# A change to a kernel

A Trainium2 kernel in raw Bass. Each change is traced through the code before it is run; then its result is given, and at the end why.

## The inputs

From the reference program:

~~~python
D_MODEL = 2048
BATCH = 1
SEQ = 256
DEPTH = 1
DEC_BATCH = 1
DEC_SEQ = 64
PAST_LEN = 512
CHUNK = 64
D_MIX = D_MODEL
GM_WIDTH = D_MIX // 2
GM_HEADS = 8
GM_HEAD_DIM = GM_WIDTH // GM_HEADS
GM_CHUNK = 128
M_WIDTH = D_MIX - GM_WIDTH
M_HEAD_DIM = 64
M_HEADS = M_WIDTH // M_HEAD_DIM
M_GROUPS = 4
M_STATE = 128
M_CONV = 4
CONV_DIM = M_WIDTH + 2 * M_GROUPS * M_STATE
SSD_CHUNK = CHUNK
IN_DIM = 2 * GM_WIDTH + M_WIDTH + CONV_DIM + M_HEADS
SPLITS = (GM_WIDTH, 2 * GM_WIDTH, 2 * GM_WIDTH + M_WIDTH, 2 * GM_WIDTH + M_WIDTH + CONV_DIM)
N_EGROUPS = 4
EXPERTS_PER_GROUP = 4
N_EXPERTS = N_EGROUPS * EXPERTS_PER_GROUP
TOP_K_INNER = 2
D_EXPERT = 512
N_MOD = 6
EPS = 1e-6
kernel_name = "hymba_gmlp_ssd_hmoe_stream_step"
~~~

The reference program's inputs, by name, type and shape:

~~~text
x_prompt: float32 [1, 256, 2048]
x_sample: float32 [1, 64, 2048]
state_ssm: float32 [1, 1, 16, 64, 128]
state_conv: float32 [1, 1, 3, 2048]
c_prompt: float32 [1, 2048]
c_sample: float32 [1, 2048]
norm1_g: float32 [1, 2048]
norm2_g: float32 [1, 2048]
w_ada: float32 [1, 2048, 12288]
b_ada: float32 [1, 12288]
w_in: float32 [1, 2048, 5136]
gm_ln_g: float32 [1, 1024]
gm_ln_b: float32 [1, 1024]
gm_w_s: float32 [1, 8, 128, 128]
gm_b_s: float32 [1, 8, 128]
conv_w: float32 [1, 4, 2048]
conv_b: float32 [1, 2048]
dt_bias: float32 [1, 16]
a_log: float32 [1, 16]
d_skip: float32 [1, 16]
mnorm_g: float32 [1, 1024]
w_out: float32 [1, 2048, 2048]
w_router_group: float32 [1, 2048, 4]
b_router_group: float32 [1, 4]
w_router_expert: float32 [1, 2048, 16]
b_router_expert: float32 [1, 16]
w_gate: float32 [1, 16, 2048, 512]
w_up: float32 [1, 16, 2048, 512]
w_down: float32 [1, 16, 512, 2048]
final_norm_g: float32 [2048]
~~~

## The kernel

This version passes the check below. Parts that the changes do not touch are left out, as marked.

~~~python
from contextlib import ExitStack
import concourse.bass as bass
from concourse import mybir
from concourse.alu_op_type import AluOpType as ALU
F32 = mybir.dt.float32
I32 = mybir.dt.int32
U32 = mybir.dt.uint32
ACT = mybir.ActivationFunctionType
AX = mybir.AxisListType
P = 128
D = 2048
KT = D // P
SEQ, DEC = 256, 64
TOK = SEQ + DEC
NT = [128, 128, 64]
OFF = [0, 128, 256]
STREAM = [0, 0, 1]
# ... lines 18 to 25 left out
N = 512
HALF = N // 2
FE = 512
NE = 16
EPS = 1e-6
# ... lines 31 to 35 left out
        self.eng, self.sem, self.n = eng, sem, 0
# ... lines 37 to 47 left out
def trunk(nc, x_prompt, x_sample, state_ssm, state_conv, c_prompt, c_sample, norm1_g, norm2_g, w_ada, b_ada,
# ... lines 49 to 52 left out
    with ctx:
        def sem(name):
            return ctx.enter_context(nc.semaphore(name))
        TOTAL = 53200
        arena = ctx.enter_context(nc.sbuf_tensor("arena", [P, TOTAL], F32))
        ptr = [0]
        def at(off, *dims):
            size = 1
            for d in dims:
                size *= d
            assert off + size <= TOTAL
            v = arena[:, off:off + size]
            if len(dims) == 2:
                v = v.rearrange("p (a b) -> p a b", a=dims[0])
            if len(dims) == 3:
                v = v.rearrange("p (a b c) -> p a b c", a=dims[0], b=dims[1])
            return v
        def take(*dims):
            size = 1
            for d in dims:
                size *= d
            off = ptr[0]
            ptr[0] += size
            return at(off, *dims)
        SLOT = 4096
        W0, W1, A0, A1, E0, E1 = range(6)
        ptr[0] = 4 * SLOT
        ident, upper, after, before, ones, iota = (take(P) for _ in range(6))
        cT = take(KT, 32)
# ... lines 82 to 90 stand in the diff
        bada = take(6, KT)
        gn = take(2, KT)
        modp = take(2, 2, KT)
        modq = take(4, 2, KT)
        hb = take(3, HEADS)
        dtt, adt = take(3, HEADS), take(3, HEADS)
# ... lines 97 to 103 stand in the diff
        xin = at(R1, 16, CW)
        scm = at(R1 + 16 * CW, 4, P)
        SA = R1 + 6144
        xs, Bt, xdt, xdd, y = at(SA, 1024), at(SA + 1024, 512), at(SA + 1536, 1024), at(SA + 2560, 1024), at(SA + 3584, 1024)
        rows8 = at(SA, D)
        rows16 = at(SA + 2048, P)
        gmraw = at(SA + 2560, 8, P)
        straw = at(SA + 3584, 8, P)
        MX = SA + 4608
        mixT = at(MX, 16, TOK)
        csto = at(MX, D)
        HT = MX + 5120
# ... lines 116 to 120 left out
        sq = at(ZB, D)
        vsq = at(MX, 1024)
        TE = VB + 3072
        TA, EM = at(TE, 2, N), at(TE + 1024, 2, N)
        acc = at(TE, 4, CO)
        lng = at(TE, 2, 1024)
        stT = at(TE + 2048, 2, 1024)
        WT = at(TE + 4096, 8, P)
        END = TE + 5120
        stout = at(SA, 16, P)
# ... lines 131 to 139 stand in the diff
        slot_off = [0, SLOT, 2 * SLOT, 3 * SLOT, EB, EB + SLOT]
        slots_ada = [at(o, 2, D) for o in slot_off]
        slots_w = [at(o, 8, N) for o in slot_off]
        yrow = at(0, 6, D)
        Xe, XeT, Ye = at(HT, D), at(HT + 2048, KT, P), at(HT + 4096, D)
        hid, hidT, sil = at(HT + 6144, N), at(HT + 6656, N), at(HT + 7168, N)
        Pm, slotno = at(HT + 7680, 3, P), at(HT + 8064, P)
        g2b, gfin = at(MX, 2, D), at(SA, D)
        ptr[0] = SA + 2048
        top1, top2, mask, gsel, prod = (take(3, NE) for _ in range(5))
        pay = take(3, COLS, 4)
        lg = take(3, 20)
# ... lines 152 to 159 left out
        PB = [ctx.enter_context(nc.psum_tensor(f"bank{i}", [P, N], F32)) for i in range(8)]
        mod_d = nc.dram_tensor("mod_rows", (4, 2, D), F32).ap()
        modf_d = nc.dram_tensor("mod_final", (4, 2, D), F32).ap()
        h2_d = nc.dram_tensor("h2_rows", (TOK, D), F32).ap()
        ye_d = nc.dram_tensor("expert_rows", (4 * TOK, D // 2), F32).ap()
        slot_in = [sem(f"slot{k}_in") for k in range(6)]
        slot_used = [sem(f"slot{k}_used") for k in range(6)]
        x_in = [sem(f"x{j}_in") for j in range(3)]
        cond_in, rows_in, gmraw_in, straw_in, small_in = map(sem, ("cond_in", "rows_in", "gmraw_in", "straw_in", "small_in"))
        consts, pe_consts, cT_clear, cT_ready = map(sem, ("consts", "pe_consts", "cT_clear", "cT_ready"))
        ssq, var, std, xn = map(sem, ("ssq", "var", "std", "xn"))
        xT, hT_v, hT_s = map(sem, ("xT", "hT_v", "hT_s"))
        rowsT, rows_out, gmT, gm_out_v, stTp, st_out = map(sem, ("rowsT", "rows_out", "gmT", "gm_out_v", "stTp", "st_out"))
        modrow_out, mod_stored, modT, mod_ready, h1_v, h1_s = map(
            sem, ("modrow_out", "mod_stored", "modT", "mod_ready", "h1_v", "h1_s"))
        xin_out, raw_saved, conv_acc, conv_silu, pads = map(sem, ("xin_out", "raw_saved", "conv_acc", "conv_silu", "pads"))
        dtp, dt_read, adt_ready, cum, cum_out, spe = map(sem, ("dtp", "dt_read", "adt_ready", "cum", "cum_out", "spe"))
        cs_t, cs_out, cs_stored = map(sem, ("cs_t", "cs_out", "cs_stored"))
        sa_x, sa_s, xs_out, scm_out, xdt_ready = map(sem, ("sa_x", "sa_s", "xs_out", "scm_out", "xdt_ready"))
        ta_ready, seg, e_out, m_ready, ydiag, yoff, y_read = map(
            sem, ("ta_ready", "seg", "e_out", "m_ready", "ydiag", "yoff", "y_read"))
        dstate, state_new, z_out, y_raw, ysq, yvar, ystd, y_ready, yT, yT_out = map(
            sem, ("dstate", "state_new", "z_out", "y_raw", "ysq", "yvar", "ystd", "y_ready", "yT", "yT_out"))
        so_t, so_out, so_stored = map(sem, ("so_t", "so_out", "so_stored"))
        lng_in, v_out, v_cen, v_sq, v_var, v_std, vn_ready, gmv_stored = map(
            sem, ("lng_in", "v_out", "v_cen", "v_sq", "v_var", "v_std", "vn_ready", "gmv_stored"))
# ... lines 186 to 195 stand in the diff
            sem, ("Pm_ready", "info", "idx_ready", "Xe_in", "XTp", "XeT_v", "XeT_s"))
        sil_out, hid_ready, HTp, hidT_ready, Ye_v, Ye_s, iout_ready, scattered, routed = map(
# ... lines 198 to 205 stand in the diff
                 2: ["sa0"], 3: ["sb0"], 4: ["sc0"], 5: ["sd0"], 7: ["se0"], 8: ["sf0", "sa1"],
                 9: ["sb1"], 10: ["sc1"], 11: ["sd1"], 12: ["se1"], 13: ["sf1", "sa2"],
                 14: ["sb2"], 15: ["sc2"], 16: ["sd2"], 17: ["se2"], 18: ["sf2", "mf", "ln"], 19: ["so"],
                 20: ["gm0"], 21: ["gm1"], 22: ["gm2"], 23: ["gu0"]}
        def pos(c):
            return 4 * (3 - c // 4) + c % 4
        POOL_COLS = 640
        def add_rows(eng, step, j, cols):
            n = NT[j]
            r0, r1, xj = yrow[0:n, 2 * j, cols], yrow[0:n, 2 * j + 1, cols], x1[0:n, j, cols]
# ... lines 216 to 223 left out
        def _(sp):
# ... lines 225 to 227 left out
            def ada(slot, m, k):
                sp.dma_start(slots_ada[slot], w_ada_v[:, 2 * k:2 * k + 2, bass.ds(m * D, D)]).then_inc(slot_in[slot], 16)
            def win(slot, n, half):
                sp.dma_start(slots_w[slot], w_in_v[:, 8 * half:8 * half + 8, bass.ds(col_of(n), N)]).then_inc(slot_in[slot], 16)
            def wout(slot, q, half):
                t0 = 8 if half == 0 else 0
                sp.dma_start(slots_w[slot], w_out_v[:, t0:t0 + 8, q * N:q * N + N]).then_inc(slot_in[slot], 16)
            for k in range(16):
                s = k % 4
                if k >= 4:
                    sp.wait_ge(slot_used[s], k // 4)
# ... lines 239 to 247 left out
            def refill(i, c, last):
# ... lines 249 to 251 left out
                for a, k in ((A0, 2), (A1, 3)):
                    sp.wait_ge(slot_used[a], 5 + 2 * n)
                    ada(a, 2 + i, 4 * c + k)
                sp.wait_ge(slot_used[W1], 5 + n)
                win(W1, n + 1, 1)
                if not last:
                    for a, k in ((A0, 0), (A1, 1)):
                        sp.wait_ge(slot_used[a], 6 + 2 * n)
# ... lines 260 to 265 left out
            sp.wait_ge(slot_used[W0], 13)
            win(W0, 9, 0)
            sp.wait_ge(slot_used[A0], 20)
            wout(A0, 0, 0)
            sp.wait_ge(slot_used[A1], 20)
            wout(A1, 0, 1)
            sp.wait_ge(slot_used[W1], 13)
            win(W1, 9, 1)
            for q, (a, b, na, nb) in enumerate(((W0, W1, 14, 14), (A0, A1, 21, 21), (W0, W1, 15, 15)), 1):
                sp.wait_ge(slot_used[a], na)
                wout(a, q, 0)
                sp.wait_ge(slot_used[b], nb)
                wout(b, q, 1)
            order = [(E0, "g", 0), (E1, "g", 1), (A0, "u", 0), (A1, "u", 1), (W0, "d", 0), (W1, "d", 1)]
            before_moe = {E0: 0, E1: 0, A0: 22, A1: 22, W0: 16, W1: 16}
            sp.wait_ge(gT_out, 6)
            sp.wait_ge(gmv_stored, 16)
            def expert(e, i):
                for s, kind, half in order:
                    if not isinstance(i, int) or before_moe[s]:
# ... lines 286 to 292 stand in the diff
                    else:
                        w = w_gate if kind == "g" else w_up
                        src = w[0, bass.ds(e, 1)].rearrange("e (p t) n -> p (e t) n", t=KT)[:, 8 * half:8 * half + 8, :]
                        dst = slots_w[s]
                    sp.dma_start(dst, src).then_inc(slot_in[s], 16)
            expert(0, 0)
            with sp.Fori(1, NE) as e:
                expert(e, e)
            sp.wait_ge(tables, 1)
            passes = sp.value_load(nit[0:1, 0:1].bitcast(I32), min_val=1, max_val=PASSES)
# ... lines 303 to 306 left out
            sp.wait_ge(routed, 1)
            ye_rows = ye_d.rearrange("(r h) (k n) -> r h k n", h=2, k=2)
            for j in range(3):
                for c in range(2):
                    r = c * TOK + OFF[j]
                    for h in range(2):
                        sp.dma_start(yrow[0:NT[j], 2 * j + c, :].rearrange("q (k h n) -> q h k n", k=2, h=2)[:, h],
                                     ye_rows[r:r + NT[j], h]).then_inc(x_in[j], 16)
            for j in range(3):
                n = NT[j]
                dst = y_prompt[0, OFF[j]:OFF[j] + n, :] if j < 2 else y_sample[0]
                sp.wait_ge(out_ready, j + 1)
                sp.dma_start(dst, x1[0:n, j, :]).then_inc(stored, 16)
            sp.wait_ge(stored, 48)
        @block.gpsimd
        def _(pool):
# ... lines 323 to 335 left out
            for r, src in ((0, conv_w[0]), (4, conv_b), (5, state_conv[0, 0])):
                pool.dma_start(rows8[r:r + src.shape[0], :], src).then_inc(rows_in, 16)
            for r, src in ((0, gm_b_s[0]), (8, mnorm_g[0].rearrange("(c p) -> c p", p=P))):
                pool.dma_start(rows16[r:r + 8, :], src).then_inc(rows_in, 16)
            pool.dma_start(gmraw, gm_w_s[0].rearrange("h t s -> t h s")).then_inc(gmraw_in, 16)
            pool.dma_start(straw, state_ssm[0, 0].rearrange("h p n -> (h p) n").rearrange("(c q) n -> q c n", q=P)).then_inc(straw_in, 16)
            pool.dma_start(bada, b_ada[0].rearrange("(m p t) -> p m t", m=6, t=KT)).then_inc(small_in, 16)
            for k, g in enumerate((norm1_g, norm2_g)):
                pool.dma_start(gn[:, k, :], g[0].rearrange("(p t) -> p t", t=KT)).then_inc(small_in, 16)
# ... lines 345 to 354 stand in the diff
                    pool.wait_ge(xin_out, 8 * i + (k + 2))
                    pool.tensor_copy(cst[:, bass.ds(c, 1), 0:3], xin[:, bass.ds(c, 1), SEQ:SEQ + 3])
                    pool.tensor_copy(cst[:, bass.ds(c, 1), 3:6], xin[:, bass.ds(c, 1), CW - 3:CW]).then_inc(raw_saved, 1)
            pool.wait_ge(cs_out, 4)
            pool.dma_start(conv_prompt[0, 0], csto[0:3, :]).then_inc(cs_stored, 16)
            pool.dma_start(conv_sample[0, 0], csto[3:6, :]).then_inc(cs_stored, 16)
            pool.wait_ge(mod_stored, 128)
            pool.dma_start(modq, mod_d.rearrange("m b (p t) -> p m b t", t=KT)).then_inc(modq_in, 16)
            pool.wait_ge(modf_ready, 1)
            pool.dma_start(modf_d.rearrange("m b (p t) -> p m b t", t=KT), modq).then_inc(modf_stored, 16)
            pool.wait_ge(ydiag, 12)
            pool.dma_start(lng[:, 0, :], gm_ln_g[0].partition_broadcast(P)).then_inc(lng_in, 16)
            pool.dma_start(lng[:, 1, :], gm_ln_b[0].partition_broadcast(P)).then_inc(lng_in, 16)
# ... lines 368 to 371 left out
            pool.wait_ge(modf_stored, 16)
            pool.dma_start(x1[0:P, 0, :], x_prompt[0, 0:P, :]).then_inc(xr_in, 16)
            pool.dma_start(x1[0:P, 1, :], x_prompt[0, P:SEQ, :]).then_inc(xr_in, 16)
            pool.dma_start(x1[0:DEC, 2, :], x_sample[0]).then_inc(xr_in, 16)
            pool.wait_ge(so_stored, 32)
            for b in range(2):
                pool.dma_start(g1b[:, b, :], modf_d[0, b].partition_broadcast(P)).then_inc(g1_in, 16)
            pool.wait_ge(vn_ready, 3)
            pool.dma_start(gm_v_sample[0, 0], v[0:DEC, 2, :]).then_inc(gmv_stored, 16)
            pool.wait_ge(slot_used[W1], 14)
            pool.wait_ge(gm_ready, 6)
# ... lines 383 to 388 stand in the diff
            pool.tensor_tensor(o, o, by_t(a2b[0:DEC, 1, :]), ALU.mult).then_inc(h2_sample, 1)
            pool.wait_ge(h2_sample, 2)
# ... lines 391 to 401 stand in the diff
            def gather(i):
                few = few_of(i)
                def rows(n):
                    pool.sem_inc(indirect_due, 1)
                    pool.indirect_dma_start(out=Xe[0:n], out_offset=None, in_=h2_d,
                                            in_offset=bass.IndirectOffsetOnAxis(ap=iin[0:n].bitcast(U32), axis=0),
# ... lines 408 to 412 left out
            def scatter(i):
                few = few_of(i)
                def rows(dst, src, last):
                    pool.sem_inc(indirect_due, 1)
                    pool.indirect_dma_start(out=dst, out_offset=bass.IndirectOffsetOnAxis(ap=iout.bitcast(U32), axis=0),
                                            in_=src, in_offset=None, bounds_check=last, oob_is_err=False).then_inc(scattered, 16)
                with pool.If(few > 0):
# ... lines 420 to 426 stand in the diff
            gather(0)
            pool.sem_inc(Ye_free, 1)
            pool.wait_ge(tables, 1)
            passes = pool.value_load(nit[0:1, 0:1].bitcast(I32), min_val=1, max_val=PASSES)
# ... lines 431 to 433 left out
            with pool.Fori(0, passes) as p:
                with pool.Fori(0, NE) as e:
# ... lines 436 to 444 left out
                    pool.sem_inc(Ye_free, 1)
            pool.wait_ge(Xe_in, 16 * NE * passes + 32)
            pool.sem_inc(routed, 1)
            pool.wait_ge(tail_in, 48)
            for j in range(3):
                pool.wait_ge(x_in[j], 80)
                add_rows(pool, step, j, slice(0, POOL_COLS)).then_inc(xf_pool, 1)
            pool.wait_ge(cs_stored, 32)
        @block.scalar
        def _(act):
            act.sem_inc(modrow_out, 1)
            act.sem_inc(xin_out, 1)
            for b, src in enumerate((c_prompt, c_sample)):
                act.dma_start(craw[:, b, :], src[0].rearrange("(p t) -> p t", t=KT)).then_inc(cond_in, 16)
# ... lines 459 to 517 left out
            def evac(n):
                act.wait_ge(slot_used[W1], 5 + n)
                half = (col_of(n) // N) % 2
                for i, (j, r, p0, c0, w) in enumerate(((0, P, 0, 0, N), (1, P, 0, 0, N), (2, DEC, 0, 0, HALF), (2, DEC, DEC, HALF, HALF))):
                    src = PB[j][p0:p0 + r, 0:w]
                    cols = slice(half * N + c0, half * N + c0 + w)
                    if n < 6:
                        act.activation(z[0:r, j, cols], src, ACT.Silu).then_inc(z_out, 1)
                    elif n < 8:
                        act.activation(v[0:r, j, cols], src, ACT.Gelu_apprx_tanh,
                                       accum_out=st[0:r, 16 + 4 * half + i:17 + 4 * half + i]).then_inc(v_out, 1)
# ... lines 529 to 541 left out
            def hook(name):
# ... lines 543 to 569 left out
                elif kind == "se":
                    act.wait_ge(y_raw, j + 1)
                    for g in range(4):
                        act.activation(xs[0:n, g * SEQ:g * SEQ + SEQ], y[0:n, g * SEQ:g * SEQ + SEQ], ACT.Square,
                                       accum_out=st[0:n, 36 + g:37 + g]).then_inc(ysq, 1)
                    act.wait_ge(yvar, j + 1)
                    act.activation(st[0:n, 44:48], st[0:n, 40:44], ACT.Sqrt).then_inc(ystd, 1)
                elif kind == "sf":
                    act.wait_ge(yT, j + 1)
                    for c in range(8):
                        act.activation(mixT[:, 8 + c, OFF[j]:OFF[j] + n], PB[3 + c // 4][:, P * (c % 4):P * (c % 4) + n],
                                       ACT.Copy, scale=bsm[:, 8 + c:9 + c]).then_inc(yT_out, 1)
                elif name == "so":
                    for k in range(4):
                        act.wait_ge(so_t, k + 1)
                        act.activation(stout[:, 4 * k:4 * k + 4, :], PB[3 + k][:, :].rearrange("p (c n) -> p c n", c=4), ACT.Copy).then_inc(so_out, 1)
                elif name == "ln":
                    vnorm()
                elif kind == "gu":
                    for t in range(3):
                        act.wait_ge(gT, 3 * j + t + 1)
                        act.activation(mixT[:, 4 - 4 * j:8 - 4 * j, OFF[t]:OFF[t] + NT[t]],
                                       PB[3 + t][:, :].rearrange("p (c l) -> p c l", c=4)[:, :, 0:NT[t]], ACT.Copy).then_inc(gT_out, 1)
            act.wait_ge(dt_abs, 1)
            act.activation(spq, spz, ACT.Exp, scale=-1.0).then_inc(spe, 1)
            for n in range(4, 10):
                for quarter in range(4):
                    if quarter == 3:
                        evac(n)
                        if n in (5, 7):
                            if n == 5:
                                act.wait_ge(mod_stored, 64)
                            modrow_move((n + 3) // 2, (n - 5) // 2, 4 + 2 * (n + 1))
# ... lines 603 to 637 stand in the diff
            def xt_out(i):
                for k in (1, 3):
                    act.wait_ge(XTp, 4 * i + (k + 1))
                    act.activation(XeT[:, 4 * k:4 * k + 4, :], PB[2 + k][:, :].rearrange("p (c l) -> p c l", c=4), ACT.Copy).then_inc(XeT_s, 1)
            xt_out(0)
            act.wait_ge(tables, 1)
            passes = act.value_load(nit[0:1, 0:1].bitcast(I32), min_val=1, max_val=PASSES)
            act.sem_inc(Ye_s, 1)
            with act.Fori(0, passes) as p:
                with act.Fori(0, NE) as e:
                    i = NE * p + e
                    act.wait_ge(slot_used[E1], i + 1)
                    act.activation(sil, PB[0][:, :], ACT.Silu).then_inc(sil_out, 1)
                    xt_out(i + 1)
                    act.wait_ge(slot_used[W1], i + 17)
                    act.wait_ge(Ye_free, i + 1)
                    for k in (1, 3):
                        act.activation(Ye[:, k * N:k * N + N], PB[2 + k][:, :], ACT.Copy).then_inc(Ye_s, 1)
            for j in range(3):
# ... lines 657 to 659 left out
                act.activation(yrow[0:n, 2 * j + 1, :], x1[0:n, j, :], ACT.Square, accum_out=st[0:n, 80 + j:81 + j]).then_inc(fsq, 1)
                act.wait_ge(fvar, j + 1)
                act.activation(st[0:n, 86 + j:87 + j], st[0:n, 83 + j:84 + j], ACT.Sqrt).then_inc(fstd, 1)
        @block.tensor
        def _(pe):
            mm, tr = nc.tensor.matmul, nc.tensor.transpose
            def arrived(slot, uses):
                pe.wait_ge(slot_in[slot], 16 * uses)
# ... lines 668 to 673 left out
            def tiles(banks, xT_, t, w, start, stop):
                for j in range(2):
                    mm(banks[j][:, :], lhsT=xT_[:, t, OFF[j]:OFF[j] + P], rhs=w, start=start, stop=stop)
                for k in range(2):
                    last = mm(banks[2][DEC * k:DEC * k + DEC, 0:HALF], lhsT=xT_[:, t, SEQ:TOK], rhs=w[:, HALF * k:HALF * k + HALF],
                              start=start, stop=stop)
                return last
# ... lines 681 to 868 left out
            for n in range(4, 10):
# ... lines 870 to 877 left out
                for quarter in range(4):
                    slot, half = (W0, W1)[quarter // 2], quarter // 2
                    if quarter % 2 == 0:
                        arrived(slot, 5 + n)
                    for t in range(4 * quarter, 4 * quarter + 4):
                        last = tiles(PB[0:3], hT, t, slots_w[slot][:, t % 8, :], t == 0, t == KT - 1)
                    if quarter % 2:
                        last.then_inc(slot_used[slot], 1)
                        if n < 8:
                            if n % 2 == 0 and half == 0:
                                pe.wait_ge(modrow_out, n // 2 + 3)
                                pe.wait_ge(dt_read, 1)
                            for a, slot_a in ((0, A0), (1, A1)):
                                arrived(slot_a, 2 * n + 5 + half)
                                ada(slot_a, 8 * (n % 2) + 4 * half + 2 * a)
# ... lines 893 to 937 stand in the diff
                    mm(PB[6][:, 16 * j:16 * j + 16], lhsT=before if k == j else ones, rhs=mask[:, k, :], start=(k == 0), stop=(k == j))
            for k in range(3):
                last = mm(PB[6][:, 48:64], lhsT=ones, rhs=mask[:, k, :], start=(k == 0), stop=(k == 2))
            last.then_inc(rankp, 1)
            def slot_info(i, e):
                pe.wait_ge(Pm_ready, i + 1)
                for j in range(3):
                    last = mm(PB[7][:, 0:4], lhsT=Pm[:, j, :], rhs=pay[:, j, bass.ds(e, 1), :] if not isinstance(e, int) else pay[:, j, e, :],
# ... lines 946 to 954 left out
            def expert(i, few):
                for bank, s0, s1, base in ((0, E0, E1, 1), (1, A0, A1, 23)):
                    for slot, t0 in ((s0, 0), (s1, 8)):
# ... lines 958 to 966 left out
                        last.then_inc(slot_used[slot], 1)
# ... lines 968 to 1008 left out
        def _(dve):
            V = nc.vector
            step = Steps(dve, dve_step)
            def col(k, n=1, r=P):
                return st[0:r, k:k + n]
            V.memset(cT, 0.0).then_inc(cT_clear, 1)
            V.memset(st, 1.0).then_inc(cT_clear, 1)
# ... lines 1016 to 1019 left out
            V.tensor_scalar(col(3, 3), col(0, 3), 1.0 / D, EPS, ALU.mult, ALU.add).then_inc(var, 1)
            dve.wait_ge(std, 1)
            step(V.reciprocal(col(9, 3), col(6, 3)))
            for j in range(3):
                n = NT[j]
                V.tensor_scalar(x[0:n, j, :], x[0:n, j, :], col(9 + j, 1, n), None, ALU.mult).then_inc(xn, 1)
# ... lines 1026 to 1031 left out
            V.tensor_scalar(st[:, 95:96], bsm[:, 0:1], 1.0, None, ALU.mult).then_inc(rows_out, 1)
            dve.wait_ge(consts, 3)
            for k in range(2):
                dve.wait_ge(gmT, k + 1)
                V.tensor_tensor(WT[:, 4 * k:4 * k + 4, :], PB[1 + k][:, :].rearrange("p (h t) -> p h t", h=4),
                                upper.unsqueeze(1).to_broadcast([P, 4, P]), ALU.mult).then_inc(gm_out_v, 1)
            dve.wait_ge(xT, 16)
# ... lines 1039 to 1046 stand in the diff
                                     bada[:, k:k + 1, :].to_broadcast([P, 2, KT]), ALU.add))
            V.scalar_tensor_tensor(modp[:, 1], modp[:, 1], 1.0, gn[:, 0:1, :].to_broadcast([P, 2, KT]), ALU.add, ALU.mult).then_inc(mod_ready, 2)
            dve.wait_ge(mod_ready, 2)
            dve.wait_ge(hT_s, 8)
            for t in range(KT):
                if t % 3 == 2:
                    continue
                for b, (o, n) in enumerate(((0, SEQ), (SEQ, DEC))):
# ... lines 1055 to 1078 left out
            V.scalar_tensor_tensor(spz, dtt, -1.0, dtt, ALU.mult, ALU.max).then_inc(dt_abs, 1)
# ... lines 1080 to 1109 left out
            def hook(name):
# ... lines 1111 to 1175 left out
                elif name == "ln":
# ... lines 1177 to 1181 left out
                    for t in range(3):
                        r = NT[t]
                        V.tensor_scalar(v[0:r, t, :], v[0:r, t, :], col(60 + t, 1, r), None, ALU.add).then_inc(v_cen, 1)
                    dve.wait_ge(v_sq, 3)
                    V.tensor_scalar(col(66, 3), col(63, 3), 1.0 / GMW, EPS, ALU.mult, ALU.add).then_inc(v_var, 1)
# ... lines 1187 to 1193 left out
                elif kind == "gm":
# ... lines 1195 to 1197 left out
                    for k in range(2):
                        V.tensor_tensor(v[0:n, j, N * k:N * k + N].rearrange("p (h d) -> p h d", h=4),
                                        PB[3 + 2 * (j % 2) + k][0:n, :].rearrange("p (h d) -> p h d", h=4),
                                        bsm[0:n, 4 * k:4 * k + 4].unsqueeze(2).to_broadcast([n, 4, P]), ALU.add).then_inc(mix_read, 1)
                elif kind == "gu":
                    o = N * (1 - j)
                    dve.wait_ge(mix_read, 6)
                    for t in range(3):
                        r = NT[t]
                        dve.wait_ge(u_out, 4 * j + t + 1 + t // 2)
                        V.tensor_tensor(v[0:r, t, o:o + N], v[0:r, t, o:o + N], z[0:r, t, o:o + N], ALU.mult).then_inc(gm_ready, 1)
            for n in range(4, 10):
                for quarter in range(4):
                    for name in HOOKS.get(4 * (n - 4) + quarter, []):
# ... lines 1212 to 1272 stand in the diff
            def first_max(out, vals, m):
                step(V.tensor_tensor(eq, vals, c4(m), ALU.is_equal))
                step(V.tensor_tensor(eq, eq, w4, ALU.mult))
                step(V.tensor_reduce(rt[:, :, 7:8], eq, AX.X, ALU.max))
                step(V.tensor_tensor(out, eq, c4(rt[:, :, 7:8]), ALU.is_equal))
            gl, el = lg[:, :, 0:4], lg[:, :, 4:20]
            step(V.tensor_reduce(rt[:, :, 0:1], gl, AX.X, ALU.max))
            V.tensor_tensor(gw, gl, c4(rt[:, :, 0:1]), ALU.subtract).then_inc(gexp_in, 1)
# ... lines 1281 to 1292 left out
            V.tensor_tensor(rt[:, :, 1:2], rt[:, :, 5:6], rt[:, :, 4:5], ALU.subtract).then_inc(gexp_in, 1)
# ... lines 1294 to 1334 left out
                dve.wait_ge(info, i + 1)
                V.scalar_tensor_tensor(itab[:, one(i)], PB[7][:, 1:2], out_mul[:, one(i)], out_add[:, one(i)], ALU.mult, ALU.add)
                V.tensor_copy(gtab[:, one(i)], PB[7][:, 2:3])
                V.tensor_scalar(iin.bitcast(U32), PB[7][:, 0:1], float(OOB), None, ALU.add).then_inc(idx_ready, 1)
            payload(0)
            dve.wait_ge(rankp, 1)
            rank(0)
            slot_tables(slice(0, NE))
            pick(0)
            indices(0)
            for p in range(1, PASSES):
                payload(p)
                rank(p)
            slot_tables(slice(NE, COLS))
            step(V.tensor_reduce(rt[:, 0, 0:1], PB[6][:, 48:64], AX.X, ALU.max))
            step(V.tensor_scalar(rt[:, 0, 1:2], rt[:, 0, 0:1], float(2 * P), 1.0, ALU.is_gt, ALU.add))
# ... lines 1351 to 1362 left out
            dve.sem_inc(Ye_v, 1)
            dve.sem_inc(hid_ready, 1)
            with dve.Fori(0, passes) as p:
                with dve.Fori(0, NE) as e:
                    i = NE * p + e
                    dve.wait_ge(slot_used[A1], i + 23)
# ... lines 1369 to 1375 left out
                    dve.wait_ge(Ye_free, i + 1)
                    V.tensor_copy(iout.bitcast(U32), itab[:, one(i)]).then_inc(iout_ready, 1)
                    dve.wait_ge(slot_used[W1], i + 17)
# ... lines 1379 to 1416 left out
~~~

## The check

Each version is built for the chip and then run in the instruction-level simulator with its race detector on. The run must end, and the outputs must be finite and agree with the reference within bounds. A version can fail by a data race, a semaphore race, a deadlock, NaN or inf, wrong values, a read of memory that it has not written, or a refusal by the build. The simulator fills memory that was never written with NaN and refuses most reads of bytes that still belong to an earlier tile.

## Change 1, to the kernel above

~~~diff
--- before.py
+++ after.py
@@ -82,9 +82,10 @@
         craw = take(2, KT)
         modrow = take(2, N)
         wdt = take(KT, HEADS)
-        wr = take(KT, 20)
+        wr = take(2, KT, 20)
         tok = take(3)
-        wrg, wre = take(KT, 4), take(KT, 16)
+        mod2 = take(2, 2, KT)
+        br_raw, wr_sum = take(20), take(40)
         cwT = take(16, 8)
         cst = take(16, 6)
         bsm = take(16)
@@ -97,7 +98,7 @@
         spz, spq, spp = take(3, HEADS), take(3, HEADS), take(3, HEADS)
         edc = take(3, 3, HEADS)
         st = take(96)
-        br = take(20)
+        br = take(2, 20)
         small_end = ptr[0]
         R1 = ptr[0]
         x = at(R1, 3, D)
@@ -131,9 +132,10 @@
         x1 = at(R1, 3, D)
         g1b = at(SA, 2, D)
         sq4 = at(SA + 4096, N)
-        h2T = mixT
+        x1T = [modrow[:, 1, :].rearrange("p (c l) -> p c l", c=4)] * 3
+        x1T_last = [at(MX + N * j, 4, P) for j in range(3)]
         s2b, a2b = at(HT, 2, D), at(HT + 4096, 2, D)
-        h2p = [at(SA, D), at(SA + 2048, D), at(SLOT, D)]
+        h2p = [at(SA, D), at(MX + 2048, D), at(SLOT, D)]
         tmp = modrow[:, 0, :]
         EB = VB
         assert EB + 2 * SLOT == END
@@ -186,10 +188,10 @@
         mixp, mix_read, u_out, gm_ready, gT, gT_out = map(sem, ("mixp", "mix_read", "u_out", "gm_ready", "gT", "gT_out"))
         modq_in, modf_ready, modf_stored, g1_in, s2_in, xr_in = map(
             sem, ("modq_in", "modf_ready", "modf_stored", "g1_in", "s2_in", "xr_in"))
-        outp_read, x1_ready, ssq2, var2, std2, rstd2, h2_ready, h2_sample, tab_clear = map(
-            sem, ("outp_read", "x1_ready", "ssq2", "var2", "std2", "rstd2", "h2_ready", "h2_sample", "tab_clear"))
+        outp_read, x1_ready, ssq2, rstd2, h2_ready, h2_sample, cleared = map(
+            sem, ("outp_read", "x1_ready", "ssq2", "rstd2", "h2_ready", "h2_sample", "cleared"))
         h2_stored = [sem(f"h2_stored{j}") for j in range(3)]
-        h2Tp, h2T_v, h2T_s, lgp = map(sem, ("h2Tp", "h2T_v", "h2T_s", "lgp"))
+        mod2_in, mod2T, wr_prod, wr_ready, x1Tp, x1T_out, lgp = map(sem, ("mod2_in", "mod2T", "wr_prod", "wr_ready", "x1Tp", "x1T_out", "lgp"))
         gexp, gexp_in, mask_ready, rankp, tables, xf_ready, xf_pool = map(
             sem, ("gexp", "gexp_in", "mask_ready", "rankp", "tables", "xf_ready", "xf_pool"))
         Pm_ready, info, idx_ready, Xe_in, XTp, XeT_v, XeT_s = map(
@@ -198,8 +200,8 @@
             sem, ("sil_out", "hid_ready", "HTp", "hidT_ready", "Ye_v", "Ye_s", "iout_ready", "scattered", "routed"))
         tail_in, fsq, fvar, fstd, out_ready, stored = map(
             sem, ("tail_in", "fsq", "fvar", "fstd", "out_ready", "stored"))
-        a_ready, dt_abs, Xe_clear, indirect_due, Ye_free = map(
-            sem, ("a_ready", "dt_abs", "Xe_clear", "indirect_due", "Ye_free"))
+        a_ready, dt_abs, indirect_due, Ye_free = map(
+            sem, ("a_ready", "dt_abs", "indirect_due", "Ye_free"))
         dve_step, pool_step, iota_int, slotno_ready = map(sem, ("dve_step", "pool_step", "iota_int", "slotno_ready"))
         block = ctx.enter_context(nc.Block())
         HOOKS = {0: ["dt", "cs"], 1: ["cum"],
@@ -286,7 +288,6 @@
                         sp.wait_ge(slot_used[s], i + before_moe[s])
                     if isinstance(i, int) and s == W1:
                         sp.wait_ge(h2_stored[2], 16)
-                        sp.wait_ge(h2Tp, 12)
                     if kind == "d":
                         src = w_down[0, bass.ds(e, 1)].rearrange("e (t p) n -> p (e t) n", p=P)[:, 2 * half:2 * half + 2, :]
                         dst = slots_ada[s]
@@ -345,10 +346,10 @@
             for k, g in enumerate((dt_bias, a_log, d_skip)):
                 pool.dma_start(hb[:, k, :], g[0].partition_broadcast(P)).then_inc(small_in, 16)
             pool.dma_start(wdt, w_in[0].rearrange("(p t) n -> p t n", t=KT)[:, :, DT0:DT0 + HEADS]).then_inc(small_in, 16)
-            pool.dma_start(wrg, w_router_group[0].rearrange("(p t) n -> p t n", t=KT)).then_inc(small_in, 16)
-            pool.dma_start(wre, w_router_expert[0].rearrange("(p t) n -> p t n", t=KT)).then_inc(small_in, 16)
-            pool.dma_start(br[:, 0:4], b_router_group[0].partition_broadcast(P)).then_inc(small_in, 16)
-            pool.dma_start(br[:, 4:20], b_router_expert[0].partition_broadcast(P)).then_inc(small_in, 16)
+            pool.dma_start(wr[:, 0, :, 0:4], w_router_group[0].rearrange("(t p) n -> p t n", p=P)).then_inc(small_in, 16)
+            pool.dma_start(wr[:, 0, :, 4:20], w_router_expert[0].rearrange("(t p) n -> p t n", p=P)).then_inc(small_in, 16)
+            pool.dma_start(br_raw[:, 0:4], b_router_group[0].partition_broadcast(P)).then_inc(small_in, 16)
+            pool.dma_start(br_raw[:, 4:20], b_router_expert[0].partition_broadcast(P)).then_inc(small_in, 16)
             with pool.Fori(0, 2) as i:
                 for k in range(8):
                     c = 8 * i + k
@@ -383,6 +384,9 @@
             for b in range(2):
                 pool.dma_start(s2b[:, b, :], modf_d[1, b].partition_broadcast(P)).then_inc(s2_in, 16)
                 pool.dma_start(a2b[:, b, :], modf_d[2, b].partition_broadcast(P)).then_inc(s2_in, 16)
+            pool.wait_ge(x1_ready, 12)
+            pool.wait_ge(ssq2, 12)
+            pool.memset(arena[:, SA + 2048:MX], 0.0).then_inc(cleared, 1)
             pool.wait_ge(s2_in, 64)
             pool.wait_ge(h2_sample, 1)
             o = by_t(h2p[2][0:DEC], out=True)
@@ -391,11 +395,8 @@
             pool.tensor_tensor(o, o, by_t(s2b[0:DEC, 1, :]), ALU.add).then_inc(h2_sample, 1)
             pool.wait_ge(h2_sample, 3)
             pool.dma_start(h2_d[SEQ:TOK, :], h2p[2][0:DEC]).then_inc(h2_stored[2], 16)
-            pool.wait_ge(h2_stored[1], 16)
-            pool.wait_ge(h2Tp, 8)
-            pool.memset(arena[:, SA + 2048:MX], 0.0).then_inc(tab_clear, 1)
             pool.wait_ge(h2_ready, 2)
-            pool.memset(Xe, 0.0).then_inc(Xe_clear, 1)
+            pool.memset(Xe, 0.0).then_inc(cleared, 1)
             last_row, last_result, last_half = pool.to_reg(TOK - 1), pool.to_reg(2 * TOK - 1), pool.to_reg(4 * TOK - 1)
             def few_of(i):
                 return pool.value_load(small_pe[0:1, slice(i, i + 1) if isinstance(i, int) else bass.ds(i, 1)].bitcast(I32), min_val=0, max_val=1)
@@ -420,7 +421,7 @@
                     rows(ye_d, Ye[:, 0:1024], last_half)
                 with pool.Else():
                     rows(ye_d.rearrange("(r h) n -> r (h n)", h=2), Ye, last_result)
-            pool.wait_ge(Xe_clear, 1)
+            pool.wait_ge(cleared, 2)
             for k in range(3):
                 pool.wait_ge(h2_stored[k], 16)
             pool.wait_ge(idx_ready, 1)
@@ -603,35 +604,38 @@
                     for name in HOOKS.get(4 * (n - 4) + quarter, []):
                         hook(name)
             hook("gu1")
-            act.sem_inc(ssq2, 1)
-            with act.Fori(0, 2) as i:
-                for c in range(2):
-                    for j in range(3):
-                        n = NT[j]
-                        act.wait_ge(x1_ready, 6 * i + (3 * c + j + 1))
-                        act.wait_ge(ssq2, 6 * i + (3 * c + j + 1))
-                        act.activation(sq4[0:n], x1[0:n, j, bass.ds(1024 * i + N * c, N)], ACT.Square,
-                                       accum_out=st[0:n, bass.ds(6 * i + (3 * c + j), 1)]).then_inc(ssq2, 1)
-            act.wait_ge(var2, 1)
-            act.activation(st[:, 6:9], st[:, 3:6], ACT.Sqrt).then_inc(std2, 1)
+            act.wait_ge(modf_stored, 16)
+            act.wait_ge(mod_stored, 128)
+            act.dma_start(tmp[0:4 * KT, 0:P], modf_d[1:3].rearrange("m b (t p) -> (m b t) p", p=P)).then_inc(mod2_in, 16)
+            for q in range(4):
+                for j in range(3):
+                    k, n = 3 * q + j, NT[j]
+                    if q:
+                        act.wait_ge(x1Tp, k - 2)
+                        if k > 3:
+                            act.wait_ge(lgp, k - 3)
+                        act.activation(x1T[j][:, :, 0:n], PB[3][:, :].rearrange("p (c l) -> p c l", c=4)[:, :, 0:n], ACT.Copy).then_inc(x1T_out, 1)
+                for j in range(3):
+                    k, n = 3 * q + j, NT[j]
+                    act.wait_ge(x1_ready, k + 1)
+                    if k:
+                        act.wait_ge(ssq2, k)
+                    act.activation(sq4[0:n], x1[0:n, j, N * q:N * q + N], ACT.Square, accum_out=st[0:n, k:k + 1]).then_inc(ssq2, 1)
+            act.wait_ge(var, 2)
+            act.activation(st[:, 6:9], st[:, 3:6], ACT.Sqrt).then_inc(std, 1)
             act.wait_ge(slot_used[W1], 16)
             act.wait_ge(rstd2, 1)
             act.activation(by_t(h2p[2][0:DEC], out=True), by_t(x1[0:DEC, 2, :]), ACT.Copy, scale=st[0:DEC, 11:12]).then_inc(h2_sample, 1)
-            for k in range(3 * 4):
-                if k in (0, 4):
-                    act.wait_ge(h2_ready, k // 4 + 1)
-                    act.dma_start(h2_d[OFF[k // 4]:OFF[k // 4] + P, :], h2p[k // 4]).then_inc(h2_stored[k // 4], 16)
-                if k % 2:
-                    j, q = k // 4, k % 4
-                    act.wait_ge(h2Tp, k + 1)
-                    act.activation(h2T[:, 4 * q:4 * q + 4, OFF[j]:OFF[j] + NT[j]],
-                                   PB[k % 4][:, :].rearrange("p (c l) -> p c l", c=4)[:, :, 0:NT[j]], ACT.Copy).then_inc(h2T_s, 1)
+            for j in range(2):
+                act.wait_ge(h2_ready, j + 1)
+                act.dma_start(h2_d[OFF[j]:OFF[j] + P, :], h2p[j]).then_inc(h2_stored[j], 16)
             act.wait_ge(gexp_in, 1)
             act.activation(gw, gw, ACT.Exp).then_inc(gexp, 1)
             act.wait_ge(gexp_in, 2)
             act.activation(rt[:, :, 2:3], rt[:, :, 1:2], ACT.Exp).then_inc(gexp, 1)
-            act.wait_ge(gexp_in, 2)
+            act.wait_ge(lgp, 12)
             act.wait_ge(h2_stored[0], 16)
+            act.wait_ge(h2_stored[1], 16)
             for b in range(2):
                 act.dma_start(g2b[:, b, :], modf_d[3, b].partition_broadcast(P)).then_inc(tail_in, 16)
             act.dma_start(gfin, final_norm_g.partition_broadcast(P)).then_inc(tail_in, 16)
@@ -893,45 +897,53 @@
                     for name in HOOKS.get(4 * (n - 4) + quarter, []):
                         hook(name)
             hook("gu1")
+            def transpose_x1(q, j):
+                k, n = 3 * q + j, NT[j]
+                pe.wait_ge(x1_ready, k + 1)
+                if q < 3 and k:
+                    pe.wait_ge(x1T_out, k)
+                bank = PB[3] if q < 3 else PB[j]
+                for c in range(4):
+                    last = tr(bank[:, P * c:P * c + n], x1[0:n, j, N * q + P * c:N * q + P * c + P], ident[0:n, 0:n])
+                last.then_inc(x1Tp, 1)
+            def logits(q, j):
+                k, n = 3 * q + j, NT[j]
+                pe.wait_ge(x1T_out, k + 1)
+                if k == 0:
+                    pe.wait_ge(wr_ready, 1)
+                src = x1T[j] if q < 3 else x1T_last[j]
+                for c in range(4):
+                    t = 4 * q + c
+                    last = mm(PB[7][0:n, 32 * k:32 * k + 20], lhsT=src[:, c, 0:n], rhs=wr[:, STREAM[j], t, :], start=(c == 0), stop=(c == 3))
+                last.then_inc(lgp, 1)
             pe.wait_ge(u_out, 8)
             pe.wait_ge(yT_out, 24)
-            with pe.Fori(0, 2) as i:
-                for c, (sa, sb, na, nb) in enumerate(((A0, A1, 21, 21), (W0, W1, 15, 15))):
-                    pe.wait_ge(outp_read, 6 * i + (3 * c + 1))
-                    for half, slot, uses in ((0, sa, na), (1, sb, nb)):
-                        arrived(slot, i + uses)
-                        if half == 1 or c == 1:
-                            pe.wait_ge(gT_out, 6)
-                        for k, t in enumerate(range(8, 16) if half == 0 else (4, 5, 6, 7, 0, 1, 2, 3)):
-                            last = tiles(PB[4 * c:4 * c + 3], mixT, t, slots_w[slot][:, t % 8, :], half == 0 and k == 0, half == 1 and k == 7)
-                        last.then_inc(slot_used[slot], 1)
-            def logits(j):
-                pe.wait_ge(h2T_v, 2 * j + 2)
-                pe.wait_ge(h2T_s, 2 * j + 2)
-                for t in range(KT):
-                    last = mm(PB[7][0:NT[j], 32 * j:32 * j + 20], lhsT=h2T[:, t, OFF[j]:OFF[j] + NT[j]], rhs=wr[:, t, :],
-                              start=(t == 0), stop=(t == KT - 1))
-                last.then_inc(lgp, 1)
-            for k in range(12):
-                j, q = k // 4, k % 4
-                n = NT[j]
-                if q == 0:
-                    if j < 2:
-                        pe.wait_ge(h2_ready, j + 1)
-                    else:
-                        pe.wait_ge(h2_sample, 3)
-                if k == 0:
-                    pe.wait_ge(outp_read, 16)
-                if k >= 4:
-                    pe.wait_ge((h2T_v, h2T_s)[k % 2], (k - 4) // 2 + 1)
-                for c in range(4):
-                    t = 4 * q + c
-                    last = tr(PB[k % 4][:, P * c:P * c + n], h2p[j][0:n, P * t:P * t + P], ident[0:n, 0:n])
-                last.then_inc(h2Tp, 1)
-                if k == 7:
-                    logits(0)
-                    logits(1)
-            logits(2)
+            for q, (sa, sb, uses) in enumerate(((A0, A1, 21), (W0, W1, 15), (A0, A1, 22), (W0, W1, 16))):
+                if q > 1:
+                    pe.wait_ge(outp_read, 3 * q - 3)
+                for half, slot in ((0, sa), (1, sb)):
+                    arrived(slot, uses)
+                    if half == 1 or q:
+                        pe.wait_ge(gT_out, 6)
+                    for k, t in enumerate(range(8, 16) if half == 0 else (4, 5, 6, 7, 0, 1, 2, 3)):
+                        last = tiles(PB[4 * (q % 2):4 * (q % 2) + 3], mixT, t, slots_w[slot][:, t % 8, :], half == 0 and k == 0, half == 1 and k == 7)
+                        if k == 7:
+                            last.then_inc(slot_used[slot], 1)
+                        if q == 0 and half == 1 and k == 3:
+                            pe.wait_ge(mod2_in, 16)
+                            tr(PB[3][:, 0:64], tmp[0:4 * KT, 0:P], ident[0:4 * KT, 0:4 * KT]).then_inc(mod2T, 1)
+                        if q == 0 and half == 1 and k == 6:
+                            pe.wait_ge(wr_prod, 1)
+                            mm(PB[3][:, 0:40], lhsT=ones, rhs=wr_sum, start=True, stop=True).then_inc(mod2T, 1)
+                        if q and 8 * half + k in (4, 7, 10):
+                            j = (8 * half + k - 4) // 3
+                            transpose_x1(q - 1, j)
+                        if q and 8 * half + k in (6, 9, 12):
+                            logits(q - 1, (8 * half + k - 6) // 3)
+            for j in range(3):
+                transpose_x1(3, j)
+            for j in range(3):
+                logits(3, j)
             pe.wait_ge(mask_ready, 1)
             for j in range(3):
                 for k in range(j + 1):
@@ -1039,8 +1051,6 @@
             step(V.memset(xin[:, :, 0:3], 0.0))
             V.tensor_copy(xin[:, :, 3 + SEQ:6 + SEQ], cwT[:, :, 5:8]).then_inc(pads, 1)
             dve.wait_ge(small_in, 176)
-            V.tensor_copy(wr[:, :, 0:4], wrg)
-            V.tensor_copy(wr[:, :, 4:20], wre)
             dve.wait_ge(modT, 1)
             for k in range(2):
                 step(V.tensor_tensor(modp[:, k], PB[6][:, 384 + 32 * k:416 + 32 * k].rearrange("p (t b) -> p b t", b=2),
@@ -1212,61 +1222,68 @@
                         hook(name)
             hook("gu1")
             dve.wait_ge(mod_stored, 128)
-            V.memset(tmp, 0.0).then_inc(outp_read, 4)
-            dve.wait_ge(outp_read, 4)
+            dve.wait_ge(mod2T, 1)
+            step(V.tensor_copy(mod2.rearrange("p m b t -> p (m b t)"), PB[3][:, 0:64]))
+            dve.wait_ge(small_in, 176)
+            prod20 = tmp[:, 0:320].rearrange("p (t e) -> p t e", e=20)
+            for b in range(2):
+                step(V.tensor_tensor(prod20, wr[:, 0], mod2[:, 0, b, :].unsqueeze(2).to_broadcast([P, KT, 20]), ALU.mult))
+                last = V.tensor_reduce(wr_sum[:, 20 * b:20 * b + 20].unsqueeze(2), tmp[:, 0:320].rearrange("p (t e) -> p e t", e=20), AX.X, ALU.add)
+                if b == 0:
+                    step(last)
+            last.then_inc(wr_prod, 1)
+            dve.wait_ge(wr_prod, 1)
+            step(V.tensor_tensor(wr[:, 1], wr[:, 0], mod2[:, 1, 1, :].unsqueeze(2).to_broadcast([P, KT, 20]), ALU.mult))
+            V.tensor_tensor(wr[:, 0], wr[:, 0], mod2[:, 1, 0, :].unsqueeze(2).to_broadcast([P, KT, 20]), ALU.mult).then_inc(wr_ready, 1)
+            dve.wait_ge(mod2T, 2)
+            step(V.tensor_tensor(br, PB[3][:, 0:40].rearrange("p (b e) -> p b e", b=2), br_raw.unsqueeze(1).to_broadcast([P, 2, 20]), ALU.add))
             dve.wait_ge(g1_in, 32)
             dve.wait_ge(xr_in, 48)
-            with dve.Fori(0, 2) as i:
-                for c, slot in enumerate((A1, W1)):
-                    dve.wait_ge(slot_used[slot], i + (21, 15)[c])
-                    for j in range(3):
-                        n = NT[j]
-                        cols = bass.ds(1024 * i + N * c, N)
-                        k = 6 * i + (3 * c + j + 5)
-                        if j < 2:
-                            last = V.tensor_tensor(tmp, PB[4 * c + j][:, :], g1b[:, 0, cols], ALU.mult)
-                        else:
-                            for h in range(2):
-                                q = slice(DEC * h, DEC * h + DEC)
-                                last = V.tensor_tensor(tmp[0:n, HALF * h:HALF * h + HALF], PB[4 * c + j][q, 0:HALF],
-                                                       g1b[q, 1, bass.ds(1024 * i + (N * c + HALF * h), HALF)], ALU.mult)
-                        last.then_inc(outp_read, 1)
-                        dve.wait_ge(outp_read, k)
-                        V.tensor_tensor(x1[0:n, j, cols], x1[0:n, j, cols], tmp[0:n], ALU.add).then_inc(x1_ready, 1)
-                        dve.wait_ge(x1_ready, 6 * i + (3 * c + j + 1))
-            dve.wait_ge(ssq2, 13)
+            for q, (slot, used) in enumerate(((A1, 21), (W1, 15), (A1, 22), (W1, 16))):
+                dve.wait_ge(slot_used[slot], used)
+                for j in range(3):
+                    k, n = 3 * q + j, NT[j]
+                    bank, cols = PB[4 * (q % 2) + j], slice(N * q, N * q + N)
+                    if j < 2:
+                        last = V.tensor_tensor(tmp, bank[:, :], g1b[:, 0, cols], ALU.mult)
+                    else:
+                        for h in range(2):
+                            r, c0 = slice(DEC * h, DEC * h + DEC), HALF * h
+                            last = V.tensor_tensor(tmp[0:n, c0:c0 + HALF], bank[r, 0:HALF], g1b[r, 1, N * q + c0:N * q + c0 + HALF], ALU.mult)
+                    last.then_inc(outp_read, 1)
+                    dve.wait_ge(outp_read, k + 1)
+                    V.tensor_tensor(x1[0:n, j, cols], x1[0:n, j, cols], tmp[0:n], ALU.add).then_inc(x1_ready, 1)
+                    dve.wait_ge(x1_ready, k + 1)
+            for j in range(3):
+                dve.wait_ge(x1Tp, 10 + j)
+                V.tensor_copy(x1T_last[j][:, :, 0:NT[j]], PB[j][:, :].rearrange("p (c l) -> p c l", c=4)[:, :, 0:NT[j]]).then_inc(x1T_out, 1)
+            dve.wait_ge(ssq2, 12)
             V.tensor_tensor(col(0, 3), col(0, 3), col(3, 3), ALU.add)
             step(V.tensor_tensor(col(6, 3), col(6, 3), col(9, 3), ALU.add))
             step(V.tensor_tensor(col(0, 3), col(0, 3), col(6, 3), ALU.add))
-            V.tensor_scalar(col(3, 3), col(0, 3), 1.0 / D, EPS, ALU.mult, ALU.add).then_inc(var2, 1)
-            dve.wait_ge(std2, 1)
+            V.tensor_scalar(col(3, 3), col(0, 3), 1.0 / D, EPS, ALU.mult, ALU.add).then_inc(var, 1)
+            dve.wait_ge(std, 2)
             V.reciprocal(col(9, 3), col(6, 3)).then_inc(rstd2, 1)
             dve.wait_ge(rstd2, 1)
             dve.wait_ge(s2_in, 64)
-            def h2_out(k):
-                j, q = k // 4, k % 4
-                dve.wait_ge(h2Tp, k + 1)
-                V.tensor_copy(h2T[:, 4 * q:4 * q + 4, OFF[j]:OFF[j] + NT[j]],
-                              PB[k % 4][:, :].rearrange("p (c l) -> p c l", c=4)[:, :, 0:NT[j]]).then_inc(h2T_v, 1)
             for j in range(2):
                 o = by_t(h2p[j], out=True)
                 step(V.scalar_tensor_tensor(o, by_t(x1[:, j, :]), col(9 + j), by_t(a2b[:, 0, :]), ALU.mult, ALU.mult))
                 V.tensor_tensor(o, o, by_t(s2b[:, 0, :]), ALU.add).then_inc(h2_ready, 1)
-                if j:
-                    h2_out(0)
-                    h2_out(2)
-            for k in (4, 6, 8, 10):
-                h2_out(k)
-            dve.wait_ge(tab_clear, 1)
+            dve.wait_ge(cleared, 1)
             V.tensor_scalar(tokm, tok, 1.0, -float(OOB), ALU.mult, ALU.add)
             V.tensor_scalar(hi, tok[:, 0:1], 63.5, None, ALU.is_gt)
             V.tensor_scalar(fold, iota, 63.5, -64.0, ALU.is_gt, ALU.mult)
             step(V.memset(rk, -1.0))
             for k in range(3):
                 V.tensor_scalar(w4[:, k, :], iota[:, 0:4], -1.0, 4.0, ALU.mult, ALU.add)
-            dve.wait_ge(lgp, 3)
+            dve.wait_ge(lgp, 12)
+            by_chunk = PB[7][:, 0:384].rearrange("p (q j e) -> p j e q", q=4, j=3)[:, :, 0:20, :]
+            V.tensor_reduce(lg[:, 0:2, :].unsqueeze(3), by_chunk[:, 0:2], AX.X, ALU.add)
+            step(V.tensor_reduce(lg[0:DEC, 2, :].unsqueeze(2), by_chunk[0:DEC, 2], AX.X, ALU.add))
             for j in range(3):
-                last = V.tensor_tensor(lg[0:NT[j], j, :], PB[7][0:NT[j], 32 * j:32 * j + 20], br[0:NT[j], :], ALU.add)
+                last = V.scalar_tensor_tensor(lg[0:NT[j], j, :], lg[0:NT[j], j, :], col(9 + j, 1, NT[j]), br[0:NT[j], STREAM[j], :],
+                                              ALU.mult, ALU.add)
             step(last)
             def c4(a):
                 return a.to_broadcast([P, 3, 4])
~~~

### Trace

1. The hunks, in order.
   - Allocations: `wr` becomes (2,KT,20), `wrg` and `wre` go, `mod2`, `br_raw` and `wr_sum` come, `br` doubles.
   - Aliases: `x1T` in `modrow[:, 1]`, `x1T_last` at MX, `h2p[1]` from SA+2048 to MX+2048.
   - Semaphores: seven go, seven come (`cleared`, `mod2_in`, `mod2T`, `wr_prod`, `wr_ready`, `x1Tp`, `x1T_out`). `var` and `std` are reused.
   - sp: `h2Tp` wait removed.
   - pool: router weights in (t p) layout, the table memset moved earlier, both memsets on `cleared`.
   - act: mod2 DMA, x1T copies, squares unrolled.
   - pe: projection unrolled, with x1 transposes (bank 3, then 0..2) and logits (bank 7) interleaved.
   - dve: folded router weights, bias, last x1T copies, a reduce over PB[7].

2. Space. Slots 16384, six constants 768, cT 512, craw 32, modrow 1024, wdt 256 give 18976. wr 640, tok 3, mod2 64, raw and sum 60 give 19743. cwT, cst and bsm add 240; bada..adt add 464; spz..spp 144, edc 144, st 96, br 40, so R1 = 20871. SA = 27015, MX = 31623, HT = 36743. `VB` is defined in left-out lines; `slotno` ends at HT+8192, and VB there gives 44935 and END = VB+8192 = 53127 words. That is 212508 bytes against 212800 in `TOTAL`, 292 bytes spare. The growth is 144 words. It fits on that layout.

3. Small loads. Is `small_in` 176 still right? bada 1, gn 2, hb 3, wdt 1, router 4 make 11 DMAs, 176. DVE waits for 176 before using `wr` and `br_raw`. Each router row is a contiguous run of 4 or 16 words, so the last dim stays contiguous.

4. mod2. Act waits `modf_stored` 16 and `mod_stored` 128, so the DRAM rows exist and the stores out of `modrow` have landed. `modf_d[1:3]` as (m b t) p is 64 rows of 128; all are written, then `mod2_in` 16. PE transposes `tmp[0:64,0:128]` into PB[3][:,0:64] after the half-1 `gT_out` 6 wait, so act's earlier bank-3 reads are over, and DVE's earlier `mix_read` reads precede `gm_ready`. DVE waits `mod2T` 1, copies, and only then overwrites `tmp` with `prod20`.

5. Weights. mod2[:,m,b,t] on partition p is channel 128t+p. The new `wr` is (t p), and the transposes take x1 columns 128t..128t+127 in natural order, so the layouts agree. `wr[:, 1]` is computed from `wr[:, 0]` with a step before `wr[:, 0]` is scaled in place; `wr_ready` follows. `wr_sum` holds per-partition sums of weight times shift; both halves are done at `wr_prod` 1. PE's ones matmul after that wait sums over partitions into PB[3][:,0:40]. Its write follows DVE's stepped copy of PB[3]. The result plus `br_raw` is `br`. Algebraically rstd·(x1·a2·w) + shift·w + b is the old logit.

6. Could the removed `outp_read` start wait leave banks exposed? q=0 writes PB[0..2]: `u_out` 8 covers evac 8 and 9. q=1 writes PB[4..6] after `gT_out` 6, which follows `gm_ready` and hence all `mix_read`. q=2 waits `outp_read` 3, q=3 waits 6: products k=0..2 and 3..5. Closed. Slot uses are A 21, W 15, A 22, W 16, matching sp's loads, and DVE waits for the same counts.

7. Bank 3 and x1T, first trip. In q=1, step 4, transpose k=0 waits `x1_ready` 1; DVE's `br` read of PB[3] is stepped before that. `x1Tp` becomes 1, act copies, `x1T_out` 1, logits 0 wait for 1 and `wr_ready`, `lgp` 1. k=1 waits `x1T_out` 1, act copy 1 waits `x1Tp` 2 and `lgp` 1 (loop k=4: k-2=2, k-3=1), so the single buffer is free. Middle, k=5: transpose waits `x1T_out` 5, act at loop k=8 waits `x1Tp` 6 and `lgp` 5. Last act copy, m=8: `x1Tp` 9, `lgp` 8. All hold.

8. Does `x1T_out` mix two engines unsafely? Act gives 1..9, DVE 10..12. DVE waits `x1Tp` 10; PE issues that transpose only after logits 8 waited for `x1T_out` 9. The writers are ordered. Transpose k=9 goes to PB[0] after `x1_ready` 10, beyond the q=2 reads; k=10 and 11 likewise.

9. Deadlock. Act does squares q=0 (needs `x1_ready` 3, fed by A1=21) before copies 0..2, while PE waits in q=1. From PE, DVE's q=0 work needs only q=0 matmuls plus `mod2T` 2, given inside q=0, before A1=21 is needed. In q=2 PE waits `x1T_out` 4; act first needs `x1_ready` 6, fed by W1=15, already issued by PE. The same for q=3 with 22. No cycle.

10. Removed memset of `tmp`: j=0,1 write all of it, and j=2 writes and reads rows 0..63. `outp_read` k+1 and `x1_ready` k+1 run 1..12 without the old offset.

11. Table memset SA+2048..MX covers g1b's second half and `sq4`. `x1_ready` 12 ends the g1b reads, `ssq2` 12 ends the squares. Neither `h2p[0]` (SA..SA+2048) nor `h2p[1]` (MX+2048..MX+4096) overlaps it. The `Xe` memset keeps `h2_ready` 2 for its overlap with `s2b`.

12. Can `cleared` 1 be met by the Xe memset? Both are on pool; the Trainium skill's PSUM page calls GpSimd's queue strict FIFO, though its GPSIMD page warns that cores may overlap across consecutive instructions. An instruction completes when all eight cores are done, and each core runs its share in order, so the first completes no later than the second. Pool also waits in between for other work. Closed.

13. MX reuse. `x1T_last` at MX..MX+1536 and `h2p[1]` are written after `x1Tp` 10, past all mixT matmuls. The `g2b` DMA over MX..MX+4096 waits `lgp` 12 and `h2_stored[1]` 16; `gfin` waits `h2_stored[0]`. PE no longer reads `h2p[2]`, so sp's `h2_stored[2]` wait suffices for W1.

14. Statistics. st columns k=0..11 are summed in four groups of three; `var` goes 1→2 and `std` 1→2 in the printed lines. `rstd2` precedes the use of col 9+j.

15. Logits. Column 32k = 96q+32j fits the view (q j e). Each four-matmul group starts and stops before another group opens in bank 7, so a later bit clear leaves its data. The reduce takes [P,2,20,4] and [64,20,4], VectorE reading PSUM. Rows 64..127 of lg[:,2] stay zero from the memset, awaited through `cleared` 1. PB[7] is reused only after `Pm_ready`, and PB[6] after `mask_ready`.

16. The riskiest new access is the single `x1T` buffer shared by three tiles, closed by `act.wait_ge(lgp, k - 3)` and `pe.wait_ge(x1T_out, k + 1)`. What remains is the thin arena margin, left-out uses of the reused semaphores, and rounding near routing ties. The forecast is a pass.

Verdict before the run: it passes the check (chance of passing: 84 in 100).

### Result

The version failed with a data race.

~~~text
RaceCondition: Single-core race (core 0)
WRITE(arena) without proper synchronization with prior op READ(arena) which is Pool instruction #83, but this WRITE is only synchronized with Pool instructions through #82.
Prior Instruction I-711 :  PL TensorTensor wait:S[h2_sample]>=1 out=[dt.float32@arena_set+4096:[[53200, 64], [1, 128], [128, 16]]] in=[dt.float32@arena_set+4096:[[53200, 64], [1, 128], [128, 16]], dt.float32@arena_set+42887:[[53200, 64], [1, 2048]]] op=AluOpType.mult  update:S[h2_sample]++1
Current Instruction I-5073 : DVE TensorScalarPtr wait:S[dve_step]>=157 out=[dt.float32@arena_set+44807:[[53200, 128], [1, 128]]] in=[dt.float32@arena_set+30550:[[53200, 128], [1, 128]], dt.float32@arena_set+30345:[[53200, 128], [1, 1]], dt.float32@arena_set+17024:[[53200, 128], [1, 128]]] op0=AluOpType.mult reverse0=False op1=AluOpType.add reverse1=False apply_transpose=False is_tensor_scalar_addr=False is_scalar_tensor_tensor=True is_tensor_tensor_scan=False negate_second_output=False  update:S[slotno_ready]++1
~~~

## Trying a fix

The message names Pool's read in I-711 (Pool #83) and DVE's write in I-5073. I-711 multiplies by `a2b[0:DEC, 1, :]`: HT = 36743, so words HT+6144 = 42887 to 44934. I-5073 writes `slotno`, HT+8064 = 44807 to 44934. DVE is ordered only through Pool #82, evidently the table memset. Change 1 moved that memset ahead of Pool's sample arithmetic, so `dve.wait_ge(cleared, 1)` no longer covers it, as `tab_clear` did. `Pm`, HT+7680 to HT+8064, overlaps the same vector. DVE needs a wait that follows #83 and precedes both uses. The `Xe` memset comes after `pool.wait_ge(h2_sample, 3)`, so waiting for `cleared` 2 supplies it, counts both increments and keeps the early table memset.

~~~diff
--- before.py
+++ after.py
@@ -1271,5 +1271,5 @@
                 step(V.scalar_tensor_tensor(o, by_t(x1[:, j, :]), col(9 + j), by_t(a2b[:, 0, :]), ALU.mult, ALU.mult))
                 V.tensor_tensor(o, o, by_t(s2b[:, 0, :]), ALU.add).then_inc(h2_ready, 1)
-            dve.wait_ge(cleared, 1)
+            dve.wait_ge(cleared, 2)
             V.tensor_scalar(tokm, tok, 1.0, -float(OOB), ALU.mult, ALU.add)
             V.tensor_scalar(hi, tok[:, 0:1], 63.5, None, ALU.is_gt)
~~~

Count 2 needs both memsets, and the second follows the sample multiply and add, so `slotno` and `Pm` are written after those reads. Pool's remaining needs are `h2_ready` 2, given by DVE before this wait, and `h2_sample` 1, given by ACT after `rstd2`; no cycle arises. Space is unchanged. A later race in left-out routing lines or a value difference near a routing tie remains possible, but a pass is likely. Chance of passing: 86 in 100.

The patched version passed the check.

The run confirms that waiting for `cleared` 2 closes the reported race; no chip ran the patched version. It cures the fault but orders more than needed: `tokm`, `hi`, `fold`, `rk` and the logit sums now wait for Pool's sample arithmetic and the `Xe` memset too. A DVE wait for `h2_sample` 2 just before `slotno` and `Pm` are first written would be narrower; those writes are in left-out lines.

## Why change 1 failed

The rule comes from the message: a write needs a wait that reaches past the last read of the same bytes on another engine. The Trainium skill's overview agrees that engines meet only through semaphores. Before the change, two paths supplied it: `dve.wait_ge(tab_clear, 1)`, and PE, which waited for `h2_sample` 3 before the transposes and logits that DVE awaited. A chip has the same missing order: an early write would corrupt the sample rows. The routing chain leaves slack, so actual harm is possible but not run.

The trace in hindsight. Step 11 went wrong. It tested the moved memset only against what it overwrites ("`x1_ready` 12 ends the g1b reads, `ssq2` 12 ends the squares") and never asked what its old place had ordered. Step 15 used "awaited through `cleared` 1" for `lg` alone. Step 13 noted that "PE no longer reads `h2p[2]`" and drew a conclusion only for sp's W1 load, not for DVE, which had inherited `h2_sample` 3 through PE.

The printed code would have shown it. The aliases put `Pm` and `slotno` inside the tail of `a2b`, and step 2 even computed where `slotno` ends. Asking which remaining DVE wait separates Pool's sample multiply from reuse of those words finds none in the printed lines. In the patched version `cleared` 2 is that wait.

Step 16 named the `x1T` buffer as the riskiest access; its counts in step 7 recount correctly, but it was not the danger. The sums of steps 2 and 3 also hold.

To carry over. When a signalling instruction is moved earlier on its engine, or a consumer between two engines is removed, list the reads and writes that the old wait covered, directly or through another engine. Check each read against every later write of those bytes, under any alias, that relied on that wait, and each write against every later read or write.
